# A change to a kernel

A Trainium2 kernel in raw Bass. Each change is traced through the code before it is run; then its result is given, and at the end why.

## The inputs

From the reference program:

~~~python
D_MODEL = 1024
BATCH = 1
SEQ = 256
DEPTH = 2
N_META = 16
BLK = 128
PAD = BLK - N_META
ROPE_THETA = 10000.0
EPS = 1e-6
NEG = -1e30
FOX_HEADS = 8
FOX_DH = 64
MLA_HEADS = 8
MLA_NOPE = 64
MLA_ROPE = 32
MLA_V = 64
MLA_QLORA = 384
MLA_KVLORA = 256
SWA_HEADS = 8
SWA_KV_HEADS = 2
SWA_DH = 64
WINDOW = 128
BRANCH_W = 512
N_BRANCH = 3
SPLIT_SIZES = (
    FOX_HEADS * FOX_DH, FOX_HEADS * FOX_DH, FOX_HEADS * FOX_DH, FOX_HEADS, BRANCH_W,
    MLA_QLORA, MLA_KVLORA, MLA_ROPE, BRANCH_W,
    SWA_HEADS * SWA_DH, SWA_KV_HEADS * SWA_DH, SWA_KV_HEADS * SWA_DH, BRANCH_W,
    N_BRANCH * D_MODEL,
)
N_IN = sum(SPLIT_SIZES)
MIX_W = D_MODEL // 4
N_BRANCH_2 = 4
CHUNK = 64
ROPE_BASE = 10000.0
CONV_K = 4
RET_HEADS = 4
RET_DK = MIX_W // RET_HEADS
RET_DV = MIX_W // RET_HEADS
SSD_HEADS = 4
SSD_P = MIX_W // SSD_HEADS
SSD_N = 128
SSD_GROUPS = 2
SSD_CONV_CH = MIX_W + 2 * SSD_GROUPS * SSD_N
GLA_HEADS = 4
GLA_DK = MIX_W // (2 * GLA_HEADS)
GLA_DV = MIX_W // GLA_HEADS
def setup_inputs(seed=0):
    out = dict(first_inputs(seed))
    for name, value in second_inputs(seed + 1).items():
        if name != "x":
            out[name + "_2"] = value
    return out
def setup_inputs(seed=0):
    import zlib
    import numpy as np
    out = dict(_drawn_inputs(seed))
    spreads = {}
    factors = {'norm_g': 3.106,
     'g_cq': 8.0,
     'g_ckv': 6.299,
     'sinks': 5.607,
     'ret_norm_g_2': 20.437,
     'ssd_conv_b_2': 3.099,
     'ssd_norm_g_2': 11.948,
     'gla_b_alpha_2': 3.5,
     'gla_norm_g_2': 21.0,
     'ml_conv_b_2': 7.532,
     'ml_b_i_2': 64.0,
     'ml_norm_g_2': 22.315,
     'final_norm_g_2': 7.742,
     'ffn_norm_g_2': 6.651}
    for name, (base, spread) in spreads.items():
        noise = np.random.default_rng([zlib.crc32(name.encode()), seed]).standard_normal(out[name].shape)
        drawn = base * np.exp(spread * noise) if base else spread * noise
        out[name] = jnp.asarray(drawn.astype(out[name].dtype))
    for name, factor in factors.items():
        out[name] = (out[name] * factor).astype(out[name].dtype)
    return out
~~~

## The kernel

This version passes the check below. Parts that the changes do not touch are left out, as marked.

~~~python
from contextlib import ExitStack
import numpy as np
import concourse.bass as bass
from concourse import mybir
F32 = mybir.dt.float32
F32R = mybir.dt.float32r
U32 = mybir.dt.uint32
ALU = mybir.AluOpType
ACT = mybir.ActivationFunctionType
AX = mybir.AxisListType
P = 128
D = 1024
KT = D // P
DEPTH = 2
META = 16
SEQ = 256
TA = META + SEQ
# ... lines 18 to 20 left out
SLOT = 2080
NSLOT = 4
NHIGH = 2
# ... lines 24 to 26 left out
LV = [64, 32, 16, 8, 4, 2, 1]
FF = 2816
EXPERTS = 8
NF = FF // P
# ... lines 31 to 39 left out
        at = sum(x.shape[1] for x in parts)
# ... lines 41 to 89 left out
def build(nc, a, consts, out, events, moe_on=True):
    ccols, _, c_shared, c_first = constants()
    with ExitStack() as ctx:
# ... lines 93 to 106 left out
        def carve(*shape):
            n = int(np.prod(shape))
            top[0] += n
            first = top[0] - n
            assert top[0] <= limit and (first >= n_low or top[0] <= n_low), (first, n, limit)
            if first < n_low:
                return shaped(mem_low[:, first:top[0]], shape)
            return shaped(mem_high[:, first - n_low:top[0] - n_low], shape)
# ... lines 115 to 117 left out
        def high_places(*shape):
            _, v = carve_both(*shape)
            return v.bitcast(F32), v
        wring, wring_r = zip(*[carve_both(SLOT) for _ in range(NSLOT)])
        hring, hring_r = zip(*[high_places(SLOT) for _ in range(NHIGH)])
        ring_end = top[0]
        h, hl = carve_both(KT, TA)
        at_hh = top[0]
        hf, hh = high_places(KT, TA)
# ... lines 127 to 134 left out
        tsc = carve(4, TA)
# ... lines 136 to 155 left out
        sm = [carve(432) for _ in range(2)]
        ptm = [carve(W2B) for _ in range(2)]
        ptx = [carve(TA) for _ in range(2)]
        assert top[0] <= at_sq + KT * TA
        top[0] = mark
        T = SEQ
        c_all = sum(n for _, n in ccols.values())
# ... lines 163 to 178 left out
        aw = [carve(W2B) for _ in range(2)]
        seg = [carve(W2B) for _ in range(2)]
# ... lines 181 to 187 left out
        lx = [carve(T) for _ in range(2)]
        lq = [carve(T) for _ in range(2)]
        lk = [carve(T) for _ in range(2)]
        o2 = sq[:, :, 0:T]
        ytok = sq.rearrange("p a b -> p (a b)")[:, 0:2 * D].rearrange("p (t d) -> p t d", t=2)
        x2, h2 = x[:, :, META:TA], h[:, :, 0:T]
        top[0] = mark
        mring = [carve(6144)]
        actb = carve(NF, T)
        assert top[0] <= after_z
# ... lines 198 to 204 stand in the diff
        act_e = carve(NF, CAP)
        htok = carve(2, D)
        assert top[0] <= after_z
        top[0] = 0
        ring4 = mring + [carve(6144)]
# ... lines 210 to 216 left out
        banks = [ctx.enter_context(nc.psum_tensor(f"bank{i}", [P, 512], F32)) for i in range(8)]
        ACC = banks[0:2]
        SB = banks[2:4]
        TB = banks[4:6]
        XB = banks[6]
# ... lines 222 to 229 left out
        def sig(name, *key, by=1):
            s = family(name)
            counts[name] += by
            new[(name, *key)] = counts[name]
            value_of[0] = s, counts[name]
            return s, by
        def at(name, *key):
            return family(name), events.get((name, *key), 1)
        w_loaded = [family(f"w_loaded{i}") for i in range(NSLOT)]
        block = ctx.enter_context(nc.Block())
        unit = {}
        chunks_before_ffn = [0]
        chunks = []
        last_use = {}
        splits = []
        tiles = []
        tile_use = {}
        tile_of = {}
        phase_end = []
# ... lines 249 to 267 left out
            def settle(self):
                if self.last:
                    self.eng.wait_ge(*self.last)
# ... lines 271 to 281 left out
        def small(name, src, n, at_=0):
# ... lines 283 to 285 left out
        for l in range(DEPTH):
            vec(f"norm_g{l}", a["norm_g"][l], 8)
# ... lines 288 to 297 left out
        for l in range(DEPTH):
            vec(f"mix_g{l}", a["mix_norm_g_2"][l], 8)
# ... lines 300 to 319 left out
            vec(f"ffn_g{l}", a["ffn_norm_g_2"][l], 8)
# ... lines 321 to 325 left out
        def ropes(l):
            return [(("wq", l, j), P) for j in range(4)] + [(("wk", l), P)] + [(("mq", l, j), 96) for j in range(HEADS)]
        def ropes2(l):
# ... lines 329 to 335 stand in the diff
        def scores2(pe, l, i):
            g, m, hd = 12 * l + i, ORDER2[i // 4], i % 4
            if g >= 2:
# ... lines 339 to 353 left out
        def pv2(pe, l, i):
# ... lines 355 to 364 left out
            for bank, lhs in ((OB, lambda t: vtok[:, m, t, 64 * hd:64 * hd + 64]), (XB, lambda t: const("ones")[:, 0:64])):
                if bank is OB or m == 3:
                    for t, c, i0 in ((0, 0, 0), (1, 256, P)):
                        ins = pe.matmul(bank[o0:o0 + 64, i0:T], lhs(t), w[:, c:c + T - i0],
# ... lines 369 to 384 left out
                    ins = pe.matmul((*SB, *TB)[hd][:, t * P:(t + 1) * P], k_[:, t * P:(t + 1) * P], q_[:, q0:q0 + P],
                                    start=True, stop=True)
            ins.then_inc(*sig("level_full", l, n))
# ... lines 388 to 393 stand in the diff
                w = mring[c % 3][:, 4096:4096 + nf * D].rearrange("p (k c) -> p k c", k=nf)
                pe.wait_ge(*at(f"mlp_w2_{c % 3}", c))
                for f in range(nf):
                    pe.wait_ge(*at("hidden", f0 + f))
                    for j in range(KT):
                        ins = pe.matmul(YB[j // 2][:, (j % 2) * T:(j % 2 + 1) * T], w[:, f, j * P:(j + 1) * P],
                                        actb[:, f0 + f, :], start=(f0 + f == 0 and j % 2 == 0),
# ... lines 401 to 418 stand in the diff
            down(11)
        def transposes(pe, g):
            pe.wait_ge(*at("p_ready", g))
# ... lines 422 to 427 left out
            for qt, (q0, nq) in enumerate(TT):
                for kt in range(qt + 1):
                    k0, nk = TT[kt]
                    dst = (XB[0:nk, q0:q0 + nq], TB[g % 2][0:nk, q0 - META:q0 - META + nq],
                           TB[g % 2][0:nk, 256:384])[kt]
                    ins = pe.transpose(dst, p[0:nq, c + k0:c + k0 + nk], const("ident", nq)[:, 0:nq])
# ... lines 434 to 449 left out
        F2 = NF
# ... lines 451 to 461 left out
        def moe_pe(pe, gemm, open_group):
# ... lines 463 to 466 left out
            for t in range(2):
                for c in range(2):
                    bank = open_group(("htok", t, c))
# ... lines 470 to 494 left out
            def body(it, e, p):
                pe.wait_ge(family("m_he"), it + p + 1)
                def down(c):
                    f0, nf = STEPS[c]
                    w = ring4[c % 4][:, 4096:4096 + nf * D].rearrange("p (k c) -> p k c", k=nf)
                    pe.wait_ge(family(f"m_w2_{c % 4}"), it * 48 + 16 * (c // 4 + 1))
                    pe.wait_ge(family("m_hidden"), it * F2 + f0 + nf + BANKS2)
# ... lines 502 to 509 left out
                for c, (f0, nf) in enumerate(STEPS):
                    pe.wait_ge(family(f"m_w13_{c % 4}"), it * 96 + 32 * (c // 4 + 1))
                    for f in range(nf):
                        F = f0 + f
                        pe.wait_ge(family("m_hidden"), it * F2 + F + 1)
# ... lines 515 to 534 left out
        def moe_sync(sp):
            def body(it, e, p):
                for c, (f0, nf) in enumerate(STEPS):
                    sp.wait_ge(family("m_slot_free"), it * 12 + c + 1)
# ... lines 539 to 547 left out
        def moe_act(act):
            A, cp = nc.scalar.activation, nc.scalar.copy
            for t in range(2):
                for c in range(2):
                    b = full(act, "htok", t, c)
                    cp(htok[:, t, 512 * c:512 * c + 512], b[:, :]).then_inc(*free("htok", t, c))
            act.wait_ge(*at("top_diff"))
            A(route[:, 7, 0:2], route[:, 6, 0:2], ACT.Exp).then_inc(*sig("top_exp"))
            def prologue(p):
                for e in range(EXPERTS):
                    act.wait_ge(family("m_gt_full"), p * EXPERTS + e + 1)
                    cp(gt[0:CAP, e, :], (XB, OB)[e % 2][0:CAP, 0:T]).then_inc(family("m_gt"), 1)
            def body(it, e, p):
                for F in range(NF):
                    act.wait_ge(family("m_up"), it * F2 + F + 1)
                    A(hid[F % 2][:, 0:CAP], ACC[F % 2][:, 0:CAP], ACT.Tanh, scale=0.5).then_inc(family("m_tanh"), 1)
                act.wait_ge(family("m_slot_free"), it * 12 + 12 + SLOTS4)
                cp(ye[0:CAP, 0:512], SB[0][0:CAP, :]).then_inc(family("m_ya"), 1)
            turns(act, prologue, body)
        def moe_dve(dve, st):
# ... lines 568 to 639 left out
            def body(it, e, p):
                for F in range(NF):
                    dve.wait_ge(family("m_tanh"), it * F2 + F + 1)
                    S3(out=hid[2 + F % 2][:, 0:CAP], in0=hid[F % 2][:, 0:CAP], scalar=1.0, in1=ACC[F % 2][:, 0:CAP],
                       op0=ALU.add, op1=ALU.mult).then_inc(family("m_silu"), 1)
                    dve.wait_ge(family("m_silu"), it * F2 + F + 1)
# ... lines 646 to 660 left out
        def _(pe):
            def open_group(name):
                n = unit[name] = len(unit)
                if n >= 2:
                    old = next(k for k, v in unit.items() if v == n - 2)
                    pe.wait_ge(*evacuated(*old))
                return ACC[n % 2]
            def gemm(name, mms, out, chunk=None):
                bank = open_group(name)
                key = fresh.pop() if fresh else None
                for i, (lhsT, rhs) in enumerate(mms):
                    if key is not None:
                        pe.wait_ge(*at("h_ready", key, i))
                    ins = pe.matmul(out(bank), lhsT, rhs, start=(i == 0), stop=(i == len(mms) - 1))
                ins.then_inc(*sig(f"acc_full{unit[name] % 2}", *name))
                if chunk is not None:
                    last_use[chunk] = (f"acc_full{unit[name] % 2}", *name)
            def chunk(pieces):
                n = len(chunks)
                chunks.append(pieces)
                pe.wait_ge(*at(f"w_loaded{n % NSLOT}", n))
                return n, [wring[n % NSLOT][:, o:o + k * c].rearrange("p (k c) -> p k c", k=k) for o, k, c, _ in pieces]
            def split_chunk(w, l, lo, hi):
                n, c = len(chunks), hi - lo
                chunks.append(w_cols(w, l, lo, hi))
                first = len(tiles)
                cuts = (0, P, c) if c > P + 16 else (0, c)
                splits.append((n, c, first))
                tiles.extend((len(splits) - 1, c0, c1) for c0, c1 in zip(cuts, cuts[1:]))
                high, low = hring_r[(len(splits) - 1) % NHIGH], wring_r[n % NSLOT]
                return n, first, *(v[:, 0:KT * c].rearrange("p (k c) -> p k c", k=KT) for v in (high, low))
            seen = [-1]
            def gemm3(name, ch, c0, m, operands, out):
                n, first, high, low = ch
                tile = max(i for i in range(first, len(tiles)) if tiles[i][1] < c0 + m)
                if tile > seen[0]:
                    pe.wait_ge(*at("w_split", tile))
# ... lines 698 to 709 stand in the diff
                for i in range(first, tile + 1):
                    if tiles[i][2] > c0:
                        tile_use[i] = event
                tile_of[name] = tile
            def feat3(name, ch, c0, m, n):
                gemm3(name, ch, c0, m, lambda w_, h_: (w_, h_[:, 0:n]), lambda b: b[0:m, 0:n])
            def tok3(name, ch, c0, m, t0, nt):
                gemm3(name, ch, c0, m, lambda w_, h_: (h_[:, t0:t0 + nt], w_), lambda b: b[0:nt, 0:m])
            def w_cols(w, l, lo, hi):
                return [(0, KT, hi - lo, w[l][:, lo:hi].rearrange("(k p) c -> p k c", p=P))]
            def feat(name, ch, w, c0, m, src, n, kt=KT):
                gemm(name, [(w[:, k, c0:c0 + m], src[:, k, 0:n]) for k in range(kt)], lambda b: b[0:m, 0:n], ch)
# ... lines 722 to 724 left out
            for j in range(KT):
                bank = open_group(("xt", j))
                for t, (t0, nt) in enumerate(TT):
                    ins = pe.transpose(bank[:, t0:t0 + nt], xs[0:nt, t * D + j * P:t * D + (j + 1) * P],
# ... lines 729 to 733 left out
            def sum_squares(name, key, n):
                bank = open_group(name)
                for k in range(KT):
                    pe.wait_ge(*at("squares", key, k))
                    ins = pe.matmul(bank[:, 0:n], const("ones"), sq[:, k, 0:n], start=(k == 0), stop=(k == KT - 1))
                ins.then_inc(*sig(f"acc_full{unit[name] % 2}", *name))
                fresh.append(key)
            for l in range(DEPTH):
                sum_squares(("ss", l), l, TA)
# ... lines 743 to 748 left out
                for c in range(2):
                    ch = split_chunk(win, l, 1024 + 256 * c, 1280 + 256 * c)
                    for t, (t0, nt) in enumerate(TT):
# ... lines 752 to 860 left out
            def norm2(key):
                sum_squares(("ss2", key), key, T)
            win = a["w_in_2"]
            for l in range(DEPTH):
# ... lines 865 to 906 left out
                def gate_units(n):
                    for _ in range(n):
                        i = gate_no[0]
                        gate_no[0] += 1
                        if i % 2 == 0:
# ... lines 912 to 918 stand in the diff
                    ins = pe.transpose(bank[:, 68 * t:68 * t + 68], rows[0:68, t * P:(t + 1) * P], const("ident", 68)[:, 0:68])
                ins.then_inc(*sig(f"acc_full{unit['rt', l] % 2}", "rt", l))
                pe.wait_ge(*at("conv_ready", l, 1))
                for t in range(2):
                    bank = open_group(("sxt", l, t))
# ... lines 924 to 930 stand in the diff
                    scores2(pe, l, i)
                    gate_units(1)
                    if i:
                        pv2(pe, l, i - 1)
                gate_units(1)
                pv2(pe, l, 11)
                for n in range(9):
                    levels2(pe, l, n)
                    gate_units(GATES_LEVEL[n])
# ... lines 940 to 950 stand in the diff
                    for j in range(KT):
                        gemm(("br2", l, n, j), [(w[:, k, j * P:(j + 1) * P], zs2[:, 2 * n + k, :]) for k in range(2)],
                             lambda b: b[:, 0:T], ch)
# ... lines 954 to 958 left out
                phase_end.append(len(tiles))
                if l and moe_on:
                    pe.sem_inc(family("m_slot_free"), 3)
                norm2(("ffn", l))
                if l == 0:
                    chunks_before_ffn[0] = len(chunks)
# ... lines 965 to 968 left out
            norm2(("final",))
            fresh.pop()
            pe.wait_ge(*at("y_normalised"))
            for t in range(2):
                for c in range(2):
                    bank = open_group(("yt", t, c))
                    for k in range(4):
                        ins = pe.transpose(bank[:, k * P:(k + 1) * P], h2[:, 4 * c + k, t * P:(t + 1) * P], const("ident"))
                    ins.then_inc(*sig(f"acc_full{unit['yt', t, c] % 2}", "yt", t, c))
        @block.sync
        def _(sp):
            def ring_chunk(n):
                if n >= NSLOT:
                    sp.wait_ge(*at(*last_use[n - NSLOT]))
                for o, k, c, src in chunks[n]:
                    sp.dma_start(wring[n % NSLOT][:, o:o + k * c].rearrange("p (k c) -> p k c", k=k), src)\
                        .then_inc(*sig(f"w_loaded{n % NSLOT}", n, by=16))
            def mlp_step(c):
                f0, nf = STEPS[c]
                if c >= 3:
                    sp.wait_ge(*at("mlp_down", c - 3))
                lo, hi = f0 * P, (f0 + nf) * P
                for m, w in enumerate((a["ffn_w1_2"], a["ffn_w3_2"])):
                    sp.dma_start(mring[c % 3][:, 2048 * m:2048 * m + KT * nf * P].rearrange("p (k c) -> p k c", k=KT),
                                 w[0][:, lo:hi].rearrange("(k p) c -> p k c", p=P)).then_inc(*sig(f"mlp_w13_{c % 3}", c, by=16))
                sp.dma_start(mring[c % 3][:, 4096:4096 + nf * D].rearrange("p (k c) -> p k c", k=nf),
# ... lines 995 to 997 left out
            sp.dma_start(xs[0:META, 0:D], a["meta_tokens"]).then_inc(*sig("x_loaded", 0, by=16))
            for t in range(2):
                sp.dma_start(xs[:, (t + 1) * D:(t + 2) * D], a["x"][0, t * P:(t + 1) * P, :])\
                    .then_inc(*sig("x_loaded", t + 1, by=16))
            sp.dma_start(cs, consts[:, 0:c_shared]).then_inc(*sig("tables", by=16))
            mid = chunks_before_ffn[0]
            for n in range(mid):
                ring_chunk(n)
# ... lines 1006 to 1016 stand in the diff
            for t in range(2):
                for c in range(2):
                    sp.wait_ge(*evacuated("yt", t, c))
                    sp.dma_start(out[0, t * P:(t + 1) * P, 512 * c:512 * c + 512], ytok[:, t, 512 * c:512 * c + 512])\
                        .then_inc(*sig("out_stored", by=16))
            sp.wait_ge(*at("out_stored"))
        @block.gpsimd
        def _(pool):
            pl = Steps(pool, "pool_own")
            pl(pool.memset(eps[:, :], EPS))
            pl.settle()
            pl(pool.memset(stat[:, :, :], 0.0))
            pl.settle()
            pl(pool.memset(qf[64:65, :, :], 1.0), sig("memory_set"))
            split_no = [0]
            def low_parts(until):
                while split_no[0] < until:
                    i = split_no[0]
                    split_no[0] += 1
                    s_, c0, c1 = tiles[i]
                    n, c, _ = splits[s_]
                    pool.wait_ge(*at("w_high", i))
                    raw, high, low = (v[:, 0:KT * c].rearrange("p (k c) -> p k c", k=KT)[:, :, c0:c1]
                                      for v in (wring[n % NSLOT], hring[s_ % NHIGH], wring_r[n % NSLOT]))
                    pl.settle()
                    pl(pool.tensor_tensor(low, raw, high, ALU.subtract), sig("w_split", i))
            for l in range(DEPTH):
                low_parts(before_gates[l])
                pool.wait_ge(*at("c_ready", l))
                for hd in range(HEADS):
                    pool.dma_start(kf[64:65, hd, :], tsc[hd:hd + 1, 3, :]).then_inc(*sig("c_moved", l, by=16))
                pool.wait_ge(*at("kr_ready", l))
                pl.settle()
                pl(pool.tensor_copy(km[64:96, 1:8, :], km[64:96, 0:1, :].broadcast_to((32, 7, TA))),
                   sig("kr_spread", l))
                low_parts(phase_end[l])
            pool.wait_ge(*at("pt_act", 24 * DEPTH - 1))
            pool.wait_ge(*at("o_full", 12 * DEPTH - 1))
            pool.dma_start(cs2, consts[:, c_first:c_all]).then_inc(*sig("tables2", by=16))
            pl.settle()
            for v in (agla, xbc[:, :, 0:3], mqk[:, :, 0:3]):
                pl(pool.memset(v, 0.0))
# ... lines 1059 to 1064 stand in the diff
            for v in (agla, xbc[:, :, 0:3], mqk[:, :, 0:3], rows):
                pl(pool.memset(v, 0.0), sig("memory_set2", 1) if v is rows else None)
                pl.settle()
            low_parts(phase_end[3])
        @block.scalar
        def _(act):
            A, cp = nc.scalar.activation, nc.scalar.copy
            st = Steps(act, "act_own")
            for i, (dst, src) in enumerate(param_dmas[:n1]):
                act.dma_start(dst, src, allow_slow_non_contiguous=True).then_inc(*sig("params", i, by=16))
            act.dma_start(cs1, consts[:, c_shared:c_first]).then_inc(*sig("tables1", by=16))
            high_no = [0]
            def freed_by(i):
                s_, _, _ = tiles[i]
                if s_ < NHIGH:
                    return -1
                (_, c, first), (_, c_old, old), (_, _, after) = splits[s_], splits[s_ - NHIGH], splits[s_ - NHIGH + 1]
                return min(old + i - first, after - 1) if c_old == c else after - 1
            def high_parts(until, done=None):
                while high_no[0] < until and (done is None or freed_by(high_no[0]) <= done):
                    i = high_no[0]
                    high_no[0] += 1
                    s_, c0, c1 = tiles[i]
                    n, c, first = splits[s_]
                    if i == first:
                        act.wait_ge(*at(f"w_loaded{n % NSLOT}", n))
                    if freed_by(i) >= 0:
                        act.wait_ge(*at(*tile_use[freed_by(i)]))
                    raw, high = (v[:, 0:KT * c].rearrange("p (k c) -> p k c", k=KT)[:, :, c0:c1]
                                 for v in (wring[n % NSLOT], hring_r[s_ % NHIGH]))
                    cp(high, raw).then_inc(*sig("w_high", i))
            def ahead(*name):
                if name in tile_of:
                    tile = tile_of[name]
                    high_parts(min(tile + 1 + AHEAD, min(e for e in (*phase_end, *before_gates.values()) if e > tile)), tile)
            def high_h(key, n):
                for k in range(KT):
                    act.wait_ge(*at("h_raw", key, k))
                    cp(hh[:, k, 0:n], h[:, k, 0:n]).then_inc(*sig("h_high", key, k))
# ... lines 1104 to 1116 left out
            for l in range(DEPTH):
# ... lines 1118 to 1190 left out
                for i in range(24):
# ... lines 1192 to 1194 left out
                    s_ = stat[:, g % 2, :]
# ... lines 1196 to 1214 left out
            for i, (dst, src) in enumerate(param_dmas[n1:]):
                act.dma_start(dst, src, allow_slow_non_contiguous=True).then_inc(*sig("params2", by=16))
# ... lines 1217 to 1219 left out
            def norm2(key, ready, last=None):
                squares(key, x2, T, ready, last)
                root(("ss2", key), 0, D, T)
# ... lines 1223 to 1237 left out
            for l in range(DEPTH):
                high_parts(phase_end[DEPTH + l - 1] + AHEAD)
                norm2(("mix", l), lambda k: at("x2_ready", k) if l == 0 else at("mlp_added", 0, k))
                high_h(("mix", l), T)
# ... lines 1242 to 1266 left out
                def gate_tanh(n):
                    for _ in range(n):
                        i = gn[0]
                        gn[0] += 1
                        b = full(act, "g2", l, i)
                        st(A(gates2[:, i, :], b[:, 0:T], ACT.Tanh, scale=0.5), free("g2", l, i))
                        ahead("g2", l, i)
                act.wait_ge(*evacuated("mf", l))
                act.wait_ge(*evacuated("al", l))
                for src, dst, n in ((tsc[0:36, 0, 0:T], 0, 36), (lg, 1, P)):
                    st(A(asc[0:n, dst, 0:T], src, ACT.Abs))
                    st.settle()
                    st(A(asc[0:n, dst, 0:T], asc[0:n, dst, 0:T], ACT.Exp, scale=-1.0))
                st(A(stat[0:4, 1, 15:16], pc(f"a_log{l}", parts=4), ACT.Exp))
# ... lines 1281 to 1287 stand in the diff
                        act.wait_ge(*at("conv_ready", l, j - 2))
# ... lines 1289 to 1295 stand in the diff
                        act.wait_ge(*at("seg_arg", g))
                        st(A(seg[g % 2][:, :], seg[g % 2][:, :], ACT.Exp), sig("seg_exp", g))
                    gate_tanh(1)
                gate_tanh(1)
                for n in range(9):
                    if n < 8:
                        act.wait_ge(*at("level_arg", l, n + 1))
                        st(A(lx[(n + 1) % 2], lx[(n + 1) % 2], ACT.Exp), sig("level_exp", l, n + 1))
# ... lines 1304 to 1318 stand in the diff
                            act.wait_ge(*at("hidden", F - 2))
# ... lines 1320 to 1325 stand in the diff
            for t in range(2):
                for c in range(2):
                    b = full(act, "yt", t, c)
                    cp(ytok[:, t, 512 * c:512 * c + 512], b[:, :]).then_inc(*free("yt", t, c))
        @block.vector
        def _(dve):
# ... lines 1332 to 1336 left out
                st(V.tensor_copy(x[:, j, :], b[:, 0:TA]), free("xt", j))
            dve.wait_ge(*at("params", n1 - 1))
            dve.wait_ge(*at("tables1"))
# ... lines 1340 to 1346 stand in the diff
                st.settle()
                for i, k in enumerate(tiles):
# ... lines 1349 to 1354 stand in the diff
            def silu_tile(l, j):
                b = full(dve, "z", l, j)
                dve.wait_ge(*at("z_tanh", l, j))
# ... lines 1358 to 1366 stand in the diff
                    dve.wait_ge(*at("c_moved", l - 1))
                st(V.tensor_scalar(tsc[0:8, 0, :], b[0:8, 0:TA], pc(f"b_f{l}", parts=8), None, ALU.add), free("ff", l))
                st.settle()
                st(V.tensor_scalar(tsc[0:8, 1, :], tsc[0:8, 0, :], 0.0, None, ALU.min))
                dve.wait_ge(*at("logf_ln", l))
                st.settle()
                st(V.tensor_tensor(tsc[0:8, 2, :], tsc[0:8, 1, :], asc[0:8, 2, :], ALU.subtract))
                st.settle()
                st(V.tensor_tensor_scan(tsc[0:8, 1, :], const("ones", 8)[:, 0:1].broadcast_to((8, TA)),
                                        tsc[0:8, 2, :], 0.0, ALU.mult, ALU.add))
                st.settle()
                st(V.tensor_scalar(tsc[0:8, 3, :], tsc[0:8, 1, :], -(64 ** 0.5), None, ALU.mult), sig("c_ready", l))
                for j in range(6):
                    silu_tile(l, j)
                def rope(name, m, cos, sin, mat_src, outs, done):
                    b = full(dve, *name)
                    st.settle()
                    st(V.tensor_tensor(tsc[0:m, 0, :], mat_src, cos, ALU.mult))
                    st(V.tensor_tensor(tsc[0:m, 1, :], b[0:m, 0:TA], sin, ALU.mult), free(*name))
                    st.settle()
                    for i, (dst, lo, hi) in enumerate(outs):
                        st(V.tensor_tensor(dst, tsc[lo:hi, 0, :], tsc[lo:hi, 1, :], ALU.add),
                           done() if i == len(outs) - 1 else None)
                rope(("krr", l), 32, const("cos32", 32), const("sin32", 32), asc[0:32, 3, :],
                     [(km[64:96, 0, :], 0, 32)], lambda: sig("kr_ready", l))
                normalise(("sscq", l), 0, f"g_cq{l}", cqkv, cqkv, range(3), None)
                normalise(("ssckv", l), 1, f"g_ckv{l}", cqkv, cqkv, (3, 4), lambda k: sig("lowrank_ready", l))
# ... lines 1394 to 1417 left out
                for i in range(24):
# ... lines 1419 to 1421 left out
                    s_ = stat[:, g % 2, :]
# ... lines 1423 to 1446 left out
                    if kind == 2:
                        st(V.tensor_tensor(s_[:, 6:9], s_[:, 6:9], s_[:, 12:15], ALU.add))
                        st.settle()
                    st(V.reciprocal(s_[:, 9:12], s_[:, 6:9]))
                    st.settle()
                    c = 0
                    for t, (t0, nt) in enumerate(TT):
                        n = t0 + nt
                        st(V.tensor_scalar(sm[g % 2][0:nt, c:c + n], sm[g % 2][0:nt, c:c + n],
                                           s_[0:nt, 9 + t:10 + t], None, ALU.mult),
# ... lines 1457 to 1462 left out
                for n in range(3):
                    for j in range(KT):
# ... lines 1465 to 1468 left out
                        dst = sq[:, j, :] if n == 0 else tsc[:, j % 4, :]
                        st(V.scalar_tensor_tensor(out=dst, in0=gates[:, n * 8 + j, :], scalar=1.0, in1=b[:, 0:TA],
                                                  op0=ALU.add, op1=ALU.mult), free("br", l, n, j))
                        if n:
                            st.settle()
                            st(V.tensor_tensor(sq[:, j, :], sq[:, j, :], dst, ALU.add),
# ... lines 1475 to 1479 left out
            normalise(("ss", DEPTH), 0, "final_g", x, x2, range(KT), lambda k: sig("x2_ready", k), d0=META)
            S3, TS, TTn = V.scalar_tensor_tensor, V.tensor_scalar, V.tensor_tensor
            dve.wait_ge(*at("params2"))
            st.settle()
            for l in range(DEPTH):
                for nm, n in (("ret_g", 2), ("gla_g", 2), ("ml_g", 2), ("d", 2)):
# ... lines 1486 to 1492 stand in the diff
                st(V.reciprocal(rstd[:, 0, 0:T], rstd[:, 0, 0:T]))
                st.settle()
# ... lines 1495 to 1500 stand in the diff
                st(TTn(tsc[:, 2, 0:T], asc[:, rope_no[name] % 2, 0:T], const("cos64")[:, 0:T], ALU.mult))
                st(TTn(tsc[:, 3, 0:T], b[:, 0:T], const("sin64")[:, 0:T], ALU.mult), free("rot", *name))
                st.settle()
                st(TTn(dst, tsc[:, 2, 0:T], tsc[:, 3, 0:T], ALU.add), sig("rope_done", rope_no[name]))
# ... lines 1505 to 1509 left out
            def conv_sum(l, j):
                src, nm, jj = (xbc[:, j, :], "ssd", j) if j < 6 else (mqk[:, j - 6, :], "ml", j - 6)
                dve.wait_ge(*(evacuated("xbc", l, j) if j < 6 else evacuated("mqk", l, jj)))
                st(TS(conv[:, j, :], src[:, 0:T], pc(f"{nm}_w{l}0", jj), pc(f"{nm}_b{l}", jj), ALU.mult, ALU.add))
                for i in range(1, 4):
                    st.settle()
                    st(S3(out=conv[:, j, :], in0=src[:, i:i + T], scalar=pc(f"{nm}_w{l}{i}", jj), in1=conv[:, j, :],
# ... lines 1517 to 1521 left out
            def scan(dst, src, op, n0, n1_):
                st(V.tensor_tensor_scan(dst, const("ones")[n0:n1_, 0:1].broadcast_to((n1_ - n0, T)), src, 0.0,
                                        ALU.mult, op))
            def pair_done(l, pair):
                m, p = ORDER2[pair // 2], pair % 2
                dve.wait_ge(*at("o2_full", 8 * l + pair))
                dst = o2[:, 2 * m + p, :]
                done = lambda: sig("o2_read", 8 * l + pair)
                if m in (0, 2):
                    st(V.tensor_copy(dst, OB[:, 0:T]), done())
                elif m == 1:
                    st(S3(out=tsc[:, 2, 0:T], in0=conv[:, p, :], scalar=pc(f"d{l}", p), in1=OB[:, 0:T], op0=ALU.mult,
                          op1=ALU.add))
                    st.settle()
                    st(S3(out=dst, in0=tsc[:, 2, 0:T], scalar=0.5, in1=zs2[:, 2 + p, :], op0=ALU.mult, op1=ALU.mult),
                       done())
                else:
                    st(TS(tsc[:, 2, 0:T], XB[:, 0:T], -1.0, None, ALU.mult))
                    st.settle()
                    st(TTn(tsc[:, 2, 0:T], tsc[:, 2, 0:T], XB[:, 0:T], ALU.max))
                    st.settle()
                    st(TTn(tsc[:, 2, 0:T], tsc[:, 2, 0:T], XB[:, 256:512], ALU.max))
                    st.settle()
                    st(V.reciprocal(tsc[:, 2, 0:T], tsc[:, 2, 0:T]))
# ... lines 1546 to 1554 stand in the diff
                for j in range(2):
                    rope2(("rq", l, j), ret_q[:, j, :])
                for j in range(2):
                    rope2(("rk", l, j), ret_k[:, j, :])
# ... lines 1559 to 1563 left out
                st(TS(tsc[0:4, 0, 0:T], b[0:4, 0:T], pc(f"dt_bias{l}", parts=4), None, ALU.add), free("sdt", l))
                b = full(dve, "mi", l)
                st(TS(tsc[32:36, 1, 0:T], b[0:4, 0:T], pc(f"b_i{l}", parts=4), None, ALU.add), free("mi", l))
                b = full(dve, "mf", l)
                st(TS(tsc[32:36, 0, 0:T], b[0:4, 0:T], pc(f"b_f2{l}", parts=4), None, ALU.add), free("mf", l))
# ... lines 1569 to 1576 left out
                st(TS(rowb[0:4, :], tsc[0:4, 0, 0:T], 0.0, None, ALU.max))
                st(TS(rowb[32:36, :], tsc[32:36, 0, 0:T], 0.0, None, ALU.min))
# ... lines 1579 to 1581 left out
                st(TTn(tsc[32:36, 2, 0:T], rowb[32:36, :], asc[32:36, 0, 0:T], ALU.subtract))
                st(TTn(lx[1], lx[0], asc[:, 1, 0:T], ALU.subtract))
                st.settle()
                st(TS(tsc[0:4, 3, 0:T], rows[64:68, :], stat[0:4, 1, 15:16], None, ALU.mult))
                st(TS(lx[0], lx[1], 1.0 / 16.0, None, ALU.mult))
                scan(rowb[32:36, :], tsc[32:36, 2, 0:T], ALU.add, 32, 36)
                st.settle()
                scan(rows[0:4, :], tsc[0:4, 3, 0:T], ALU.add, 0, 4)
                scan(lg, lx[0], ALU.add, 0, P)
                st(TTn(rows[32:36, :], tsc[32:36, 1, 0:T], rowb[32:36, :], ALU.subtract))
                st.settle()
                st(TS(rowa[0:4, :], rows[0:4, :], -1.0, None, ALU.mult))
                scan(tsc[32:36, 2, 0:T], rows[32:36, :], ALU.max, 32, 36)
# ... lines 1595 to 1631 left out
                def level(n):
# ... lines 1633 to 1639 left out
                    s_ = (*LV, P)[n - 1]
# ... lines 1641 to 1643 left out
                    mid = g4[:, :, 0, s_ - 1:s_].broadcast_to((P, nb, s_))
# ... lines 1645 to 1649 left out
                def pick(n):
                    dve.wait_ge(*at("level_full", l, n))
                    for hd in range(4):
                        b = (*SB, *TB)[hd]
                        done = sig("gla_picked", l, n) if hd == 3 else None
# ... lines 1655 to 1674 left out
                for m, (nm, k0) in enumerate((("ret", 0), ("ssd", 2), ("gla", 3), ("ml", 5))):
                    for p in range(2):
                        j = 2 * m + p
                        k = 2 if m == 1 else k0 + p
                        dst = zs2[:, j, :] if m == 1 else tsc[:, j % 4, 0:T]
                        st.settle()
                        st(S3(out=dst, in0=o2[:, j, :], scalar=pc(f"{nm}_g{l}", p), in1=roots[:, k, :], op0=ALU.mult,
                              op1=ALU.mult), sig("y2_ready", l, m) if m == 1 and p else None)
                        if m != 1:
                            st.settle()
                            st(S3(out=zs2[:, j, :], in0=zs2[:, j, :], scalar=1.0 if m == 3 else 0.0, in1=dst,
                                  op0=ALU.add, op1=ALU.mult), sig("y2_ready", l, m) if p else None)
                st.settle()
                for n in range(4):
                    for j in range(KT):
# ... lines 1690 to 1693 left out
                        dst = sq[:, j, 0:T] if n == 0 else tsc[:, j % 4, 0:T]
                        st(S3(out=dst, in0=gates2[:, n * 8 + j, :], scalar=1.0, in1=b[:, 0:T], op0=ALU.add,
                              op1=ALU.mult), free("br2", l, n, j))
                        if n:
                            st.settle()
                            st(TTn(sq[:, j, 0:T], sq[:, j, 0:T], dst, ALU.add),
                               sig("merged_ready", DEPTH + l) if n == 3 and j == 7 else None)
                st(V.tensor_copy(stat[0:1, 0, 14:15], stat[0:1, 0, 13:14]), sig("mix_done", l))
                for j in range(KT):
# ... lines 1703 to 1709 stand in the diff
                        dve.wait_ge(*at("up_tanh", F))
                        st(S3(out=hid[2 + F % 2], in0=hid[F % 2], scalar=1.0, in1=u1, op0=ALU.add, op1=ALU.mult))
                        dve.wait_ge(*at("up1", F))
                        st.settle()
                        st(S3(out=actb[:, F, :], in0=hid[2 + F % 2], scalar=0.5, in1=u3, op0=ALU.mult, op1=ALU.mult),
                           sig("hidden", F))
# ... lines 1716 to 1722 left out
            norm2(("final",), "final_g2", lambda k: sig("y_normalised"))
        return new
def kernel(**inputs):
# ... lines 1726 to 1730 left out
    for _ in range(2):
# ... lines 1732 to 1738 left out
~~~

## The check

Each version is built for the chip and then run in the instruction-level simulator with its race detector on. The run must end, and the outputs must be finite and agree with the reference within bounds. A version can fail by a data race, a semaphore race, a deadlock, NaN or inf, wrong values, a read of memory that it has not written, or a refusal by the build. The simulator fills memory that was never written with NaN and refuses most reads of bytes that still belong to an earlier tile.

## Change 1, to the kernel above

~~~diff
--- before.py
+++ after.py
@@ -198,7 +198,7 @@
         top[0] = upper
         mring += [carve(6144), carve(6144)]
         top[0] = at_hh
-        hid = [carve(T) for _ in range(4)]
+        hid = [tsc[:, i, 0:T] for i in range(4)]
         he = carve(KT, CAP)
         assert top[0] <= n_low
         top[0] = mark + 6144
@@ -329,7 +329,8 @@
             return [((nm, l, j), P) for nm in ("rq", "rk") for j in range(2)]
         R = [r for l in range(DEPTH) for r in ropes(l)] + [r for l in range(DEPTH) for r in ropes2(l)]
         rope_no = {name: i for i, (name, _) in enumerate(R)}
-        GATES_LEVEL = (2, 2, 1, 1, 1, 1, 1, 1, 1)
+        GATES_BEFORE = (4, 2)
+        GATES_LEVEL = (2, 1, 1, 1, 1, 1, 1, 1, 1)
         NORMS = [("blk64", (0,)), ("blk64", (1,)), ("ones", (2, 3)), ("blk64", (4,)), ("blk64", (5,)),
                  ("blk64", (6,)), ("blk64", (7,))]
         ORDER2 = (0, 1, 3, 2)
@@ -388,6 +389,12 @@
         YB = [*SB, *TB]
         UB = [(ACC[0], ACC[1]), (XB, OB)]
         STEPS = [(2 * c, 2) for c in range(10)] + [(20, 1), (21, 1)]
+        def up_parts(F, m):
+            c, (f0, nf) = next((c, s_) for c, s_ in enumerate(STEPS) if s_[0] <= F < s_[0] + s_[1])
+            raw = mring[c % 3][:, 2048 * m:2048 * m + KT * nf * P].rearrange("p (k c) -> p k c", k=KT)
+            rest = (v[:, KT * P * m:KT * P * (m + 1)].rearrange("p (k c) -> p k c", k=KT)
+                    for v in (hring[F % NHIGH], hring_r[F % NHIGH], wring_r[F % NSLOT]))
+            return c, raw[:, :, (F - f0) * P:(F - f0 + 1) * P], *rest
         def mlp(pe, l):
             def down(c):
                 f0, nf = STEPS[c]
@@ -401,18 +408,20 @@
                                         stop=(f0 + f == NF - 1), skip_group_check=True)
                 ins.then_inc(*sig("mlp_down", c))
             for c, (f0, nf) in enumerate(STEPS):
-                pe.wait_ge(*at(f"mlp_w13_{c % 3}", c))
                 for f in range(nf):
                     F = f0 + f
                     if F >= 2:
                         pe.wait_ge(*at("hidden", F - 2))
+                    pe.wait_ge(*at("up_split", F))
+                    high, low = (v[:, 0:2 * KT * P].rearrange("p (m k c) -> p m k c", m=2, k=KT)
+                                 for v in (hring_r[F % NHIGH], wring_r[F % NSLOT]))
                     for m in range(2):
-                        w = mring[c % 3][:, 2048 * m:2048 * m + KT * nf * P].rearrange("p (k c) -> p k c", k=KT)
                         for k in range(KT):
                             if F == 0 and m == 0:
                                 pe.wait_ge(*at("h_ready", ("ffn", l), k))
-                            ins = pe.matmul(UB[F % 2][m][:, 0:T], w[:, k, f * P:(f + 1) * P], h2[:, k, :],
-                                            start=(k == 0), stop=(k == KT - 1))
+                            for i, (w_, h_) in enumerate(((high, hh), (high, hl), (low, hh))):
+                                ins = pe.matmul(UB[F % 2][m][:, 0:T], w_[:, m, k, :], h_[:, k, 0:T],
+                                                start=(k == 0 and i == 0), stop=(k == KT - 1 and i == 2))
                         ins.then_inc(*sig(f"up{m}", F))
                 if c:
                     down(c - 1)
@@ -698,12 +707,16 @@
                     seen[0] = tile
                 bank = open_group(name)
                 key = fresh.pop() if fresh else None
-                for k in range(KT):
-                    if key is not None:
-                        pe.wait_ge(*at("h_ready", key, k))
-                    for i, (w_, h_) in enumerate(((high, hh), (high, hl), (low, hh))):
-                        lhsT, rhs = operands(w_[:, k, c0:c0 + m], h_[:, k, :])
-                        ins = pe.matmul(out(bank), lhsT, rhs, start=(k == 0 and i == 0), stop=(k == KT - 1 and i == 2))
+                kinds = ((high, hh, "h_high"), (high, hl, "h_ready"), (low, hh, None))
+                order = [(k, i) for k in range(KT) for i in range(3)]
+                if key is not None:
+                    order = [(k, i) for k in range(KT) for i in (0, 2)] + [(k, 1) for k in range(KT)]
+                for k, i in order:
+                    w_, h_, event = kinds[i]
+                    if key is not None and event:
+                        pe.wait_ge(*at(event, key, k))
+                    lhsT, rhs = operands(w_[:, k, c0:c0 + m], h_[:, k, :])
+                    ins = pe.matmul(out(bank), lhsT, rhs, start=((k, i) == order[0]), stop=((k, i) == order[-1]))
                 event = f"acc_full{unit[name] % 2}", *name
                 ins.then_inc(*sig(*event))
                 last_use[n] = event
@@ -912,7 +925,7 @@
                             gate_chunk[:] = split_chunk(win, l, 3868 + 128 * i, 3868 + 128 * i + 256)
                         feat3(("g2", l, i), gate_chunk, i % 2 * P, P, T)
                 gate_chunk = []
-                gate_units(2)
+                gate_units(GATES_BEFORE[0])
                 pe.wait_ge(*at("rows_ready", l))
                 bank = open_group(("rt", l))
                 for t in range(2):
@@ -924,7 +937,7 @@
                     for j in range(2):
                         ins = pe.transpose(bank[:, j * P:(j + 1) * P], conv[:, j, t * P:(t + 1) * P], const("ident"))
                     ins.then_inc(*sig(f"acc_full{unit['sxt', l, t] % 2}", "sxt", l, t))
-                gate_units(1)
+                gate_units(GATES_BEFORE[1])
                 pe.wait_ge(*at("conv_ready", l, 9))
                 for i in range(12):
                     g = 12 * l + i
@@ -940,11 +953,11 @@
                 pe.wait_ge(*at("gla_picked", l, 8))
                 for i in range(12, 16):
                     pv2(pe, l, i)
-                gate_units(2)
+                gate_units(1)
                 pe.wait_ge(*at("o_squares", l))
                 for k, (mat, parts_) in enumerate(NORMS):
                     gemm(("ssm", l, k), [(const(mat), squ[:, t, :]) for t in parts_], lambda b: b[:, 0:T])
-                gate_units(3)
+                gate_units(2)
                 for n in range(4):
                     ch, (w,) = chunk([(0, 2, D, a["w_branch_2"][l, n].rearrange("(k p) c -> p k c", p=P))])
                     pe.wait_ge(*at("y2_ready", l, n))
@@ -1006,11 +1019,10 @@
             sp.wait_ge(*at("mix_done", 0))
             for c in range(3):
                 mlp_step(c)
-            for n in range(mid, mid + NSLOT):
-                ring_chunk(n)
             for c in range(3, 12):
                 mlp_step(c)
-            for n in range(mid + NSLOT, len(chunks)):
+            sp.wait_ge(*at("up1", NF - 1))
+            for n in range(mid, len(chunks)):
                 ring_chunk(n)
             if moe_on:
                 moe_sync(sp)
@@ -1059,6 +1071,14 @@
                 pl.settle()
             pool.wait_ge(*at("merged_ready", DEPTH - 1))
             pl(pool.memset(rows, 0.0), sig("memory_set2", 0))
+            low_parts(phase_end[2])
+            pool.wait_ge(*at(*last_use[chunks_before_ffn[0] - 1]))
+            for F in range(NF):
+                pool.wait_ge(*at("up_high", F))
+                for m in range(2):
+                    _, raw, high, _, low = up_parts(F, m)
+                    pl.settle()
+                    pl(pool.tensor_tensor(low, raw, high, ALU.subtract), sig("up_split", F) if m else None)
             low_parts(phase_end[2] + AHEAD)
             pool.wait_ge(*at("ffn_done"))
             pl.settle()
@@ -1281,7 +1301,7 @@
                 st.settle()
                 for dst, n in ((0, 36), (1, P)):
                     st(A(asc[0:n, dst, 0:T], asc[0:n, dst, 0:T], ACT.Ln, bias=1.0), sig("ln2", l, dst))
-                gate_tanh(2)
+                gate_tanh(GATES_BEFORE[0])
                 for j in range(10):
                     act.wait_ge(*at("conv_sum", l, j))
                     if j >= 2:
@@ -1289,7 +1309,7 @@
                     st(A(asc[:, 2 + j % 2, 0:T], conv[:, j, :], ACT.Tanh, scale=0.5), sig("conv_tanh", l, j))
                 act.wait_ge(*at("rows_ready", l))
                 st(A(rowe[0:4, :], rowb[32:36, :], ACT.Exp, scale=-1.0), sig("rowe_ready", l))
-                gate_tanh(1)
+                gate_tanh(GATES_BEFORE[1])
                 for i in range(12):
                     g = 12 * l + i
                     if i >= 4:
@@ -1304,15 +1324,27 @@
                     gate_tanh(GATES_LEVEL[n])
                 act.wait_ge(*at("o2_done", l))
                 st(A(squ, o2, ACT.Square), sig("o_squares", l))
-                gate_tanh(2)
+                gate_tanh(1)
                 for k in range(7):
                     name = ("ssm", l, k)
                     b = full(act, *name)
                     st(A(roots[:, k, :], b[:, 0:T], ACT.Sqrt, bias=eps[:, 0:1], scale=1.0 / (256 if k == 2 else 64)),
                        free(*name))
-                gate_tanh(3)
+                gate_tanh(2)
+                def up_high(F):
+                    if F >= NHIGH:
+                        act.wait_ge(*at("up1", F - NHIGH))
+                    for m in range(2):
+                        c, raw, _, high, _ = up_parts(F, m)
+                        act.wait_ge(*at(f"mlp_w13_{c % 3}", c))
+                        st(cp(high, raw), sig("up_high", F) if m else None)
+                if l == 0:
+                    act.wait_ge(*at(*last_use[splits[tiles[phase_end[2] - 1][0]][0]]))
+                    for F in range(NHIGH):
+                        up_high(F)
                 norm2(("ffn", l), lambda k: evacuated("wo2", l, k))
                 if l == 0:
+                    high_h(("ffn", l), T)
                     for F in range(NF):
                         act.wait_ge(*at("up0", F))
                         if F >= 2:
@@ -1320,6 +1352,9 @@
                         else:
                             act.wait_ge(*at("h_ready", ("ffn", l), KT - 1))
                         st(A(hid[F % 2], UB[F % 2][0][:, 0:T], ACT.Tanh, scale=0.5), sig("up_tanh", F))
+                        if F + NHIGH < NF:
+                            up_high(F + NHIGH)
+                    act.wait_ge(*at("up1", NF - 1))
             if moe_on:
                 moe_act(act)
             norm2(("final",), lambda k: at("moe_added"))
@@ -1340,7 +1375,7 @@
             for l in range(DEPTH):
                 c = pcol1[f"negsink{l}"][0]
                 st(V.tensor_scalar(par1[:, c:c + 8], par1[:, c - 8:c], -1.0, None, ALU.mult))
-            def normalise(name, slot, gcol, src, dst, tiles, done, n=TA, d0=0):
+            def normalise(name, slot, gcol, src, dst, tiles, done, n=TA, d0=0, then=None):
                 dve.wait_ge(*evacuated(*name))
                 st.settle()
                 st(V.reciprocal(rstd[:, slot, 0:n], rstd[:, slot, 0:n]))
@@ -1349,6 +1384,10 @@
                     st(V.scalar_tensor_tensor(out=dst[:, k, 0:n - d0], in0=src[:, k, d0:n], scalar=pc(gcol, i),
                                               in1=rstd[:, slot, d0:n], op0=ALU.mult, op1=ALU.mult),
                        done(i) if done else None)
+                    if then and i:
+                        then(i - 1)
+                if then:
+                    then(KT - 1)
             def low_h(key, k, n):
                 dve.wait_ge(*at("h_high", key, k))
                 st(V.tensor_tensor(hl[:, k, 0:n], h[:, k, 0:n], hf[:, k, 0:n], ALU.subtract), sig("h_ready", key, k))
@@ -1358,9 +1397,8 @@
                 st(V.scalar_tensor_tensor(out=zs[:, j, :], in0=zs[:, j, :], scalar=1.0, in1=b[:, 0:TA],
                                           op0=ALU.add, op1=ALU.mult), free("z", l, j))
             for l in range(DEPTH):
-                normalise(("ss", l), 0, f"norm_g{l}", x, h, range(KT), lambda k: sig("h_raw", l, k))
-                for k in range(KT):
-                    low_h(l, k, TA)
+                normalise(("ss", l), 0, f"norm_g{l}", x, h, range(KT), lambda k: sig("h_raw", l, k),
+                          then=lambda k: low_h(l, k, TA))
                 b = full(dve, "ff", l)
                 st.settle()
                 if l:
@@ -1486,7 +1524,7 @@
                     c = pcol2[f"{nm}{l}"][0]
                     st(TS(par2[:, c:c + n], par2[:, c:c + n], 0.5, None, ALU.mult),
                        sig("par2_ready") if (l, nm) == (DEPTH - 1, "d") else None)
-            def norm2(key, g, out_sig):
+            def norm2(key, g, out_sig, then=None):
                 name = ("ss2", key)
                 dve.wait_ge(*evacuated(*name))
                 st.settle()
@@ -1495,6 +1533,10 @@
                 for k in range(KT):
                     st(S3(out=h2[:, k, :], in0=x2[:, k, :], scalar=pc(g, k), in1=rstd[:, 0, 0:T], op0=ALU.mult,
                           op1=ALU.mult), out_sig(k))
+                    if then and k:
+                        then(k - 1)
+                if then:
+                    then(KT - 1)
             def rope2(name, dst):
                 b = full(dve, "rot", *name)
                 st.settle()
@@ -1546,9 +1588,7 @@
                     st.settle()
                     st(TTn(dst, tsc[:, 2, 0:T], OB[:, 0:T], ALU.mult), done())
             for l in range(DEPTH):
-                norm2(("mix", l), f"mix_g{l}", lambda k: sig("h_raw", ("mix", l), k))
-                for k in range(KT):
-                    low_h(("mix", l), k, T)
+                norm2(("mix", l), f"mix_g{l}", lambda k: sig("h_raw", ("mix", l), k), lambda k: low_h(("mix", l), k, T))
                 if l == 0:
                     dve.wait_ge(*at("tables2"))
                 dve.wait_ge(*at("memory_set2", l))
@@ -1703,7 +1743,11 @@
                     b = full(dve, "wo2", l, j)
                     st(S3(out=x2[:, j, :], in0=b[:, 0:T], scalar=0.5, in1=x2[:, j, :], op0=ALU.mult, op1=ALU.add),
                        free("wo2", l, j))
-                norm2(("ffn", l), f"ffn_g{l}", lambda k: sig("h_ready", ("ffn", l), k))
+                if l == 0:
+                    norm2(("ffn", l), f"ffn_g{l}", lambda k: sig("h_raw", ("ffn", l), k),
+                          lambda k: low_h(("ffn", l), k, T))
+                else:
+                    norm2(("ffn", l), f"ffn_g{l}", lambda k: sig("h_ready", ("ffn", l), k))
                 if l == 0:
                     for F in range(NF):
                         u1, u3 = (b_[:, 0:T] for b_ in UB[F % 2])
~~~

### Trace

1. Hunks in diff order.
 - `hid` becomes four rows of `tsc`; `he` now starts at `at_hh`.
 - `GATES_BEFORE` and `GATES_LEVEL` move gate units earlier, on PE and ACT.
 - `up_parts(F, m)` gives views of `mring` (raw), `hring`/`hring_r` slot F%2 and `wring_r` slot F%4.
 - `mlp` replaces its up matmuls by three products, and waits `up_split` in place of `mlp_w13`.
 - `gemm3` reorders a fresh group and waits `h_high`.
 - Sync moves the layer 1 ring loads behind `up1` 21.
 - Pool gains 22 x 2 subtractions; ACT gains `up_high` copies and `high_h(("ffn", 0))`.
 - DVE interleaves `low_h` with the normalisations.

2. Gate counts. Old: 2+1+12+1+11+2+3 = 32. New: 4+2+12+1+(2+8)+1+2 = 32. ACT's `gate_tanh` calls use the same constants at the matching places. Chunk numbers follow PE's call order, and sync loads in that order. Can a second gate after `sxt` block? `open_group` makes it wait for the evacuation of `sxt` 1, where one gate waited only for `sxt` 0. The next gate in the old score loop had the same wait, one `scores2` later. The evacuating lines are left out; neither `conv_sum`, `conv_ready` nor ACT's conv loop shows a wait on a gate unit. Nothing printed forms a cycle.

3. `up_parts` shapes. Step 0: nf=2, so raw is `2048*m` to `2048*m+2048`, viewed as 8 x 256; F=1 takes columns 128:256. Steps 10 and 11 have nf=1: 1024 words, 8 x 128. High and low take `1024*m` to `1024*(m+1)`, which ends at 2048, under SLOT 2080. The generator is unpacked in the return, so m is right. Five values come back; ACT takes the fourth (`hring_r`) and Pool takes the third (`hring`, F32) and the fifth. PE's view `p m k c` has the same layout. ACT copies F32 to F32R and Pool subtracts SBUF operands of [128, 8, 128], the same kinds as in `high_parts` and `low_parts`; Pool touches no PSUM.

4. First fill of the ring slots. ACT waits the last use of the last split chunk of phase 2 before writing `hring` 0 and 1. PE matmuls complete in program order, as the Trainium skill states on the TensorE page, so all earlier readers of the high parts are done. Pool's reads precede `w_split`, which PE awaited. Pool waits `last_use[chunks_before_ffn[0] - 1]` before writing `wring_r`; that is the last chunk PE opened before the FFN. Its surrounding wo2 lines are left out; with chunks used in call order, every slot is then free.

5. Reuse in steady state. For F=8: `up_high(8)` waits `up1` 6, so PE has read high of 6; Pool had read it before `up_split` 6. Pool waits `up_high` 8, which follows `up1` 6 and therefore `up1` 4, the last reader of low slot 0. Is the m=0 copy covered, as only m=1 raises `up_high`? The PSUM page gives strict FIFO queues for ScalarE, and both copies run on that engine. A separate question is whether this establishes completion of the first write. FIFO is about queue order; the page does not spell out completion for two ACT ops. The printed DVE lines use the same form across engines: `y2_ready` is raised only for p=1 over two writes. That is support rather than proof, so a small doubt stays. On Pool, `pl.settle()` between m=0 and m=1 makes `up_split` cover both.

6. Raw reuse in `mring`. `mlp_step(c)` waits `mlp_down` c-3. PE issues `down(c-3)` after the ups of step c-2, having passed `up_split` for every F of step c-3; those splits follow ACT's and Pool's raw reads. Both w13 DMAs raise the same event, whose recorded value is after the second, so ACT's wait covers both. Closed.

7. Deadlock in the MLP loop. ACT at F=4 runs tanh 4, then `up_high(6)` needs the load of step 3, which needs `mlp_down` 0. PE issued `down(0)` after F=3, with hidden 0 and 1 present: satisfied. At F=19, `up_high(21)` needs step 11, hence `mlp_down` 8. PE issues `down(8)` after F=19, needing hidden 16 and 17, which need tanh 17 only. PE at F=20 needs `up_split` 20, produced after ACT's F=18. F=21's copy was issued at F=19, and 20 and 21 issue none. No cycle.

8. Deadlock before the loop. ACT waits `mlp_w13_0` ahead of the FFN squares. Sync issues that after `mix_done` 0, raised by DVE after the branch merge. ACT has already evacuated all gates and `ssm` units. `br2` is freed by DVE, and `wo2` by DVE, so neither visibly needs ACT. Branch and output chunks have n < `mid`, loaded before the wait. Pool has finished `low_parts(phase_end[2])`, needed by the last gates. Closed.

9. `h` for FFN layer 0. `h, hl = carve_both(...)` gives one storage under two dtypes, so `low_h` destroys `h`. Does anything still read full `h2` in layer 0? `mlp` now reads `hh` and `hl` only, and ACT's `high_h` copy is before `low_h` through `h_high`. PE's `h_ready` k follows `low_h` k, which waited `h_high` k, so both operands exist. Layer 1 keeps plain `h_ready`, as MoE reads `h2`. `hh` is overwritten only after `h_raw`, which follows PE's sum of squares and so the last gate matmul.

10. Interleaved `low_h`. DVE: h0, h1, low 0 (waits `h_high` 0), h2, low 1, ..., low 7. ACT's `high_h` needs `h_raw` 0 first, already raised. DVE's own read of h after its write is ordered through `h_raw` and `h_high`, which answers the Vector page's warning about same-engine reads. Every k gets one call.

11. `gemm3` fresh order: (0,0),(0,2),(1,0),...,(7,2),(0,1),...,(7,1). Item 2 reads `hh` k after `h_high` k was awaited by item 0; item 1 waits `h_ready`. Start is the first entry and stop the last, 24 products in all. Keys l and ("mix", l) both have `h_high`, since DVE waits for them. All `h_ready` have passed before later groups.

12. `hid` in `tsc`. It moves because `hh` is now live in the FFN. DVE's last `tsc` uses are in the merge, before `h_raw`; ACT writes tanh 0 after `up0` 0 and all `h_ready`. For F>=2 it waits hidden F-2. Layer 1's DVE writes follow its own `up_tanh` waits. Row width 272 holds 256. `tsc` is used beside `aw`, `seg` and `lx`, though its placement against `upper` and any use of it in DVE's MoE prologue are in left-out lines. `he` only shrinks the total below `n_low`, and serves MoE after layer 1's last `hh` read.

13. Layer 1 ring. Sync loads after `up1` 21, so PE has read the last low part and Pool has written it. ACT waits `up1` 21 before its next high parts; Pool's `low_parts(phase_end[2] + AHEAD)` then follows ACT's copies at the layer 1 start, none of which needs `ffn_done`. Closed.

14. Precision: the dropped low-by-low term is the one that `gemm3` already drops on the other projections. PSUM banks in `UB` keep their old guards (`hidden` F-2, `h_ready`).

15. Weighing: no printed line fails. The riskiest new access is Pool writing low parts into `wring_r` slots that served the weight ring; `pool.wait_ge(*at(*last_use[chunks_before_ffn[0] - 1]))` and the later `up1` chain close it. The remaining doubts are `tsc` in unseen MoE lines and the single increment for two ACT copies. The forecast is a pass.

Verdict before the run: it passes the check (chance of passing: 82 in 100).

### Result

The version passed the check.

## Why change 1 passed

A near version deadlocked:

~~~text
DeadlockException: Deadlock detected!
simulate(): machine quiescent with 5 timeline(s) still parked — deadlock:
  Core 0: PE waits for PL, PL waits for PE.
  The program has branches, so an instruction said to be still to come may never run.
  Core 0: PE is stuck at I-5093 (EventSemaphore, just before kernel.py:719): w_split (Sem111) is 120 and must be >= 121. PL I-12652 (TensorTensor, kernel.py:1054) would add 1, but comes 67 instructions after I-12541, where PL is stuck; 123 more instructions would add to it.
[cut]
~~~

From that version to this one:

~~~diff
--- before.py
+++ after.py
@@ -1072,4 +1072,5 @@
             pool.wait_ge(*at("merged_ready", DEPTH - 1))
             pl(pool.memset(rows, 0.0), sig("memory_set2", 0))
+            low_parts(phase_end[2])
             pool.wait_ge(*at(*last_use[chunks_before_ffn[0] - 1]))
             for F in range(NF):
~~~

The change could most easily have broken in the order of Pool's program. `pool.wait_ge(*at(*last_use[chunks_before_ffn[0] - 1]))` waits for PE's last weight chunk before the FFN. PE reaches that chunk only after the layer's split GEMMs, and `gemm3` makes each one that needs a new tile wait at `pe.wait_ge(*at("w_split", tile))`. Only Pool's `low_parts` raises `w_split`. So `low_parts(phase_end[2])` must precede the wait, and here it does.

The near version lacks that line. Its low parts came only in `low_parts(phase_end[2] + AHEAD)`, after the wait and the FFN loop. The message shows the cycle: PE is stuck with `w_split` at 120, needing 121, and the TensorTensor that would add 1, I-12652, comes 67 instructions after I-12541, where Pool is stuck. The message does not name Pool's wait, but it says that Pool waits for PE. Between the `rows` memset and those low parts, the `last_use` wait is the only wait on an event that PE raises; `up_high` is raised by ACT.

The kernel before the change had no such wait: `low_parts(phase_end[2] + AHEAD)` directly followed the `rows` memset.

The rule comes from the code and the message: an in-order engine must not wait for another engine's later work before supplying what that work needs.

The trace in hindsight. The forecast was right. Step 8 decided it: "Pool has finished `low_parts(phase_end[2])`, needed by the last gates". Step 15 ranked the slot overwrite as riskiest instead.

Step 5 is false in "The printed DVE lines use the same form". In the `y2_ready` loop, `st.settle()` stands between the p=0 and p=1 writes, whereas `up_high` has no settle between its two copies.

That doubt is settled by the pass for the simulator only; on the chip it is not run. The `tsc` doubt is likewise settled there. Steps 2, 4 and 12 rested partly on left-out lines.

To carry over. When work is inserted into an in-order engine's program behind a wait on another engine, check that everything the other engine needs to reach that event is issued before the wait.
